# Transformer forward pass with mixed attention branches, 512 tokens, width 1024

A Trainium2 kernel in Tile, and a series of changes to it. Each change is traced through the code, then its result is given.

The kernel runs one forward pass over 512 tokens of width 1024: a first mixer, a convolutional feed-forward block, then further layers with mixers, `swiglu` blocks and gated per-layer terms. Most activations stay in SBUF as [128, 512] tiles, and most matrix products split both operands into a high and a low F32R part that the tensor engine accumulates in PSUM. Python generators that stand for pieces of work are interleaved by a queue, by `merge` and by `beside`, and this fixes the order of the code. `S` gives each tile a tag with a fixed number of slots, kept in `self.slots`, to which the current `phase` adds its own, or the shared tag `T` when `self.slots` has no such tag. Tile derives waits from the tiles' reads and writes, and a new tile of a full tag waits until an older one has had its last use.

## The kernel

This version passes the check below. Parts that the changes do not touch are left out, as marked.

~~~python
import math
from contextlib import ExitStack, contextmanager
import numpy as np
import concourse.bass as bass
import concourse.tile as tile
from concourse import mybir
from concourse.bass import AP
F32 = mybir.dt.float32
F32R = mybir.dt.float32r
BF16 = mybir.dt.bfloat16
I32 = mybir.dt.int32
U32 = mybir.dt.uint32
AF = mybir.ActivationFunctionType
OP = mybir.AluOpType
AX = mybir.AxisListType
P = 128
T = 512
NT = 4
D = 1024
KD = 8
FF = 2816
KF = 22
NEG = -1e30
TAKEN = -3e38
def shape_constants():
# ... lines 26 to 63 left out
    onehot[bucket[ok], np.arange(640)[ok]] = 1
    c["buckets"] = onehot
    c["future"] = np.where(ok, f(0), f(NEG))[None]
    return {k: np.ascontiguousarray(v.astype(f)) for k, v in c.items()}
PASS = 0.2134 / 512
CS, CE, AS, AE, WT = 0.0, 0.85, 0.0, 0.8, 180
FB, SK = {"W": 5, "P": 3}, 1
FS = dict(W=18, G=8, Y=4, A=16)
AO = 8
BO = {"W": 6, "P": 2}
DRAM, DRAM1 = True, True
MBK = {"W": 2, "P1": 3, "P2": 3}
MW, MQ, MV = 10, 8, "hq"
BR = True
BP, LP = {"W": 6, "P": 2}, True
POW, MP = 2, 0
LOW = 200
KEEP = 2
EARLY = 3
LATE = 5.0, 8.0
FF_SLOTS = dict(U=16, S=16, B=16, V4=4)
THIRDS = (0, 1, 2, 3), (4, 5, 6, 7), (8, 9, 10)
BESIDE = 0, 0, 1, 0, 1, 0, 0
BOTH = 0, 0, 3, 0, 2, 0, 0
PLAIN, UP = 3, (4, 6, 8, 10)
MA, MB, YN = 13, 13, 8
RAW, SPL = 3, 3
AHEAD, EVAC, BEHIND = 1000, -1000, 1000
class Work:
    def __init__(self, gen):
        self.gen, self.done = gen, False
class Stream:
    def __init__(self, gen, n, start, end, lane=""):
        self.gen, self.n, self.start, self.end, self.lane = gen, n, start, end, lane
        self.blocked = None
        self.at = 0.0
    def time(self):
        return self.start + (self.end - self.start) * self.at / self.n
class Scale:
    def __init__(self, R=None, r=None):
        self.R, self.r = R, r
class Net:
    def __init__(self, ctx, tc, a):
        self.tc, self.nc, self.a = tc, tc.nc, a
        nc = tc.nc
        pool = lambda **k: ctx.enter_context(tc.tile_pool(**k))
# ... lines 110 to 130 left out
        self.ident = cp.tile([P, P], F32, name="ident")
        nc.sync.dma_start(self.ident, a["ident"])
        self.ones = cp.tile([P, 1], F32, name="ones")
        nc.vector.memset(self.ones, 1.0)
        self.mhalf = cp.tile([P, POW], F32, name="mhalf")
        nc.vector.memset(self.mhalf, -0.5)
        self.halfpi = cp.tile([P, 1], F32, name="halfpi")
        nc.vector.memset(self.halfpi, math.pi / 2)
        self.identb = cp.tile([P, P], BF16, name="identb")
        nc.vector.tensor_copy(self.identb, self.ident)
        self.identr = cp.tile([P, P], F32R, name="identr")
        nc.vector.tensor_copy(self.identr, self.ident)
    def push(self, gen, soon=False):
        w = Work(gen)
        self.queue.insert(1 if soon else len(self.queue), w)
        return w
# ... lines 147 to 163 left out
    def later(self, *items):
        self.late += [(self.clock + t, f) for t, f in items]
    def run_late(self, all=False):
        while self.late and (all or self.clock >= self.late[0][0]):
            self.late[0][1]()
# ... lines 169 to 173 left out
    def result(self, evac, j, p):
        if self.late:
            self.held.append((evac, j, p))
        else:
            evac(j, p)
    def need(self, *works):
        while not all(w.done for w in works):
            self.step()
        if self.held:
            self.run_late(True)
    def drain(self):
        while self.queue:
            self.step()
    def merge(self, streams, total, end):
# ... lines 188 to 193 left out
        while live:
            ready = [s for s in live if s.blocked is None or s.blocked()]
            if not ready:
                self.step()
                continue
            s = min(ready, key=Stream.time)
            if self.queue and self.spent / total * end < s.time():
                self.step()
                continue
            self.lane, tc.cur_priority = s.lane, s.rank
            try:
                s.blocked = next(s.gen)
                s.at += s.blocked is None
            except StopIteration:
                live.remove(s)
            self.lane, s.rank = "", tc.cur_priority
        self.drain()
        tc.cur_priority = max([self.rank] + [s.rank for s in streams])
        self.rank = None
    def nm(self, s):
        self.n += 1
        return f"{s}{self.n}"
    PLACE = {"h": "H", "mix": "H", "xh": "X", "xl": "X", "mh": "X", "ml": "X", "uh": "U", "ul": "U",
             "sxh": "S", "sxl": "S", "wb": "B", "wt4": "V4",
             "qk": "W", "V": "W", "rc": "W", "hq": "Q", "yh": "Y", "yl": "Y", "oh": "Y", "ol": "Y", "gate": "G"}
    SHORT = ("sv", "R", "sq", "g", "u", "hd", "cv", "rows", "out", "lv", "rst", "rt")
    def S(self, name="s", dt=F32):
        tag = self.PLACE.get(name, "T" if name in self.SHORT else "A" + self.lane)
        if tag not in self.slots:
            tag = "T"
        return self.pools[tag].tile([P, T], dt, name=self.nm(name), tag=tag, bufs=self.slots[tag])
    @contextmanager
    def phase(self, banks, **slots):
        pool = lambda **k: self.tc.tile_pool(name=self.nm("ph"), bufs=1, reuse_waits="tile", **k)
        with pool() as p, pool(space=bass.MemoryType.PSUM) as q:
            self.slots.update(slots)
            self.pools.update(dict.fromkeys(slots, p))
            self.banks, self.bank_pool = banks, q
            yield
        for t in slots:
            del self.slots[t], self.pools[t]
    def bank(self, tag, name):
        if tag not in self.banks:
            tag = next(t for t in ("P", "P2", "W") if t in self.banks)
        return self.bank_pool.tile([P, T], F32, name=self.nm(name), tag="b" + tag, bufs=self.banks[tag])
    def ps(self):
        return self.bank("P" + self.lane, "p")
# ... lines 241 to 246 left out
    def pair(self, name):
        return self.Pair([self.S(name) for _ in range(2)])
    def act(self, group, *args, **kw):
        if group != self.group:
            self.group, self.before, self.members = group, self.members, []
            if group == "log":
                with self.after(self.before):
                    self.nc.scalar.preload_act_table_set("natural_log_exp_and_others")
        with self.after(self.before):
            self.members.append(self.nc.scalar.activation(*args, **kw).ins)
    @contextmanager
    def after(self, instructions):
        with ExitStack() as stack:
            for i in instructions[-40:]:
                stack.enter_context(self.tc.issue_after(i))
            yield
    def small(self, n, name="m"):
        return self.tp.tile([P, n], F32, name=self.nm(name), tag=f"t{n}")
    def copy(self, out, in_):
# ... lines 266 to 268 left out
        else:
            self.nc.vector.tensor_copy(out, in_)
    def split(self, src, hi, lo, scale=None):
        nc = self.nc
        if scale is None:
            nc.scalar.activation(hi, src, AF.Copy)
            nc.vector.tensor_tensor(lo, src, hi.bitcast(F32), op=OP.subtract)
        else:
            nc.scalar.activation(hi, src, AF.Copy, scale=scale)
            nc.vector.scalar_tensor_tensor(lo, src, scale, hi.bitcast(F32), op0=OP.mult, op1=OP.subtract)
    def wunit(self, W, k0, nk, segs, rep=1):
# ... lines 280 to 284 left out
        raw = self.rp.tile([P, 1024], F32, name=self.nm("raw"), tag="raw")
# ... lines 286 to 298 left out
        wh = self.wp.tile([P, 1024], F32R, name=self.nm("wh"), tag="wh")
        wl = self.wp.tile([P, 1024], F32R, name=self.nm("wl"), tag="wl")
# ... lines 301 to 312 left out
    def units(self, W, K, segs, rep=1):
        ncol = sum(n for _, n in segs) * rep
        step = max(1, min(K, 1024 // ncol))
        for k0 in range(0, K, step):
            nk = min(step, K - k0)
            yield k0, nk, self.wunit(W, k0, nk, segs, rep)
    def acc(self, out, wh, wl, xh, xl, first, last, swap=False, shared=False):
        mm, tc = self.nc.tensor.matmul, self.tc
        own = tc.cur_priority
# ... lines 322 to 327 left out
        tc.cur_priority = own + 3
    def proj_a(self, W, K, segs, xh, xl, evac, rep=1, m=P, n=T):
        ncol = sum(n for _, n in segs) * rep
        nm = ncol // m
        ps = [self.wps() for _ in range(nm)]
        for k0, nk, (h, l) in self.units(W, K, segs, rep):
            for j in range(nm):
                for k in range(nk):
                    self.acc(ps[j][:m, :n], h[:, k, j * m:(j + 1) * m], l[:, k, j * m:(j + 1) * m],
                             xh[k0 + k], xl[k0 + k], k0 + k == 0, k0 + k == K - 1)
                if k0 + nk == K:
                    self.result(evac, j, ps[j])
                yield nk * 3 * n * PASS
    def proj_b(self, W, K, segs, xh, xl, evac):
# ... lines 342 to 348 left out
        for k0, nk, (h, l) in self.units(W, K, segs):
            for t in range(NT):
                for k in range(nk):
                    s = slice(t * P, (t + 1) * P)
                    self.acc(ps[t], h[:, k], l[:, k], xh[k0 + k][:, s], xl[k0 + k][:, s],
                             k0 + k == 0 and (not shared or t % 2 == 0), k0 + k == K - 1, swap=True, shared=shared)
                if k0 + nk == K:
                    self.result(evac, t, ps[t])
                yield nk * 3 * ncol * PASS
    def half_sums(self, x, after):
        nc, tt = self.nc, self.nc.vector.tensor_tensor
        out = [([], []) for _ in range(4)]
        for g in range(2):
            f = {}
            for k in (2 * g, 2 * g + 1, 2 * g + 4, 2 * g + 5):
                f[k] = self.S("uh")
                with self.after(after):
                    if x.src:
                        nc.scalar.activation(f[k], x.src[k], AF.Copy, scale=x.gain(k))
                    else:
                        tt(f[k], x.hi[k].bitcast(F32), x.lo[k].bitcast(F32), op=OP.add)
            s = [self.S("uh") for _ in range(4)]
            for i in range(2):
                a, b = f[2 * g + i], f[2 * g + i + 4]
                one, two, c = slice(0, 256), slice(256, 512), slice(256 * i, 256 * i + 256)
                tt(s[0][:, c], a[:, two], b[:, two], op=OP.add)
                tt(s[1][:, c], s[0][:, c], a[:, one], op=OP.subtract)
                tt(s[2][:, c], a[:, one], a[:, two], op=OP.subtract)
                tt(s[3][:, c], b[:, one], s[1][:, c], op=OP.subtract)
            for t, (hi, lo) in zip(s, out):
                h, l = self.S("sxh", F32R), self.S("sxl", F32R)
                self.split(t, h, l)
                for y, z in ((hi, h), (lo, l)):
                    y += [z[:, :256], z[:, 256:]]
        return out
    def seven(self, W, c0, x, sums, evac):
        nc, tt = self.nc, self.nc.vector.tensor_tensor
        raw = []
        for k0 in (0, 4):
            t = self.rp.tile([P, 1024], F32, name=self.nm("raw"), tag="raw").rearrange("p (k c) -> p k c", k=4)
            nc.sync.dma_start(t, W[k0 * P:(k0 + 4) * P, c0:c0 + 256].rearrange("(k p) c -> p k c", p=P))
            raw += [t[:, :, :P], t[:, :, P:]]
        b11, b12, b21, b22 = raw
        both = [self.wp.tile([P, 1024], F32R, name=self.nm(n), tag=n) for n in ("wh", "wl")]
        four = lambda t: t.rearrange("p (k c) -> p k c", k=4)
        def minus(a, b):
            t = four(self.S("wt4"))
            tt(t, a, b, op=OP.subtract)
            return t
        def parts(src, at=None):
            if at is None:
                hi, lo = (four(self.S("wb", F32R)) for _ in range(2))
            else:
                hi, lo = (four(t[:, at * T:(at + 1) * T]) for t in both)
            self.split(src, hi, lo)
            return hi, lo
        one, two = slice(0, 256), slice(256, 512)
        cut = lambda k0, c: tuple([t[:, c] for t in y[k0:k0 + 4]] for y in (x.hi, x.lo))
        bank, other = self.wps(), self.wps()
        X, y, z, v = bank[:, one], bank[:, two], other[:, one], other[:, two]
        def product(out, b, a, first=False):
            for k in range(4):
                self.acc(out, b[0][:, k], b[1][:, k], a[0][k], a[1][k], first and k == 0, k == 3, shared=True)
            return 4 * 3 * 256 * PASS
        def keep(p):
            t = self.S("sv")
            nc.scalar.activation(t[:, one], p, AF.Copy)
            return t[:, one]
        t1 = minus(b12, b11)
        B11, T1 = parts(b11, 0), parts(t1)
        t2 = minus(b22, t1)
        T2, B21 = parts(t2), parts(b21, 1)
        T3, B22 = parts(minus(b22, b12)), parts(b22)
        T4 = parts(minus(b21, t2))
        time = product(X, B11, cut(0, one), True)
        p1 = keep(X)
        yield time
        time = product(z, T1, sums[0], True)
        p5 = keep(z)
        yield time
        time = product(y, T2, sums[1])
        tt(y, y, p1, op=OP.add)
        tt(z, y, p5, op=OP.add)
        yield time
        yield product(X, B21, cut(4, one))
        time = product(y, T3, sums[2])
        tt(v, y, p5, op=OP.add)
        yield time
        time = product(z, B22, sums[3])
        evac(1, other)
        yield time
        time = product(y, T4, cut(4, two))
        evac(0, bank)
        yield time
    def beside(self, long, short, at):
        for i, t in enumerate(long):
            yield t
            for _ in range(at[i]):
                yield next(short)
        yield from short
    def columns(self, parts, dma):
        nc = self.nc
        total = sum(ap.shape[0] for _, ap in parts)
        colt = self.cp.tile([P, total], F32, name=self.nm("colt"))
        at = 0
        groups = []
        for key, ap in parts:
            self.cols[key] = colt[:, at:at + ap.shape[0]]
            r = 0
            while r < ap.shape[0]:
                g, o = divmod(at + r, P)
                n = min(P - o, ap.shape[0] - r)
                if g == len(groups):
                    groups.append([])
                groups[g].append((o, ap[r:r + n]))
                r += n
            at += ap.shape[0]
        for g, items in enumerate(groups):
            t = self.S("rows")
            rows = min(P, total - g * P)
            for o, ap in items:
                dma(t[o:o + ap.shape[0], :P], ap)
            p = self.ps()
            nc.tensor.transpose(p[:, :rows], t[:rows, :P], self.ident[:rows, :rows])
            nc.vector.tensor_copy(colt[:, g * P:g * P + rows], p[:, :rows])
    def col(self, key, i=0):
        return self.cols[key][:, i:i + 1]
    class Next:
        def __init__(self, net, gain, scales=(None,)):
            self.net, self.gain, self.scales = net, gain, scales
            self.hi, self.lo = [None] * KD, [None] * KD
            self.acc = [None] * len(scales)
            self.src = [None] * KD
        def add(self, k, t):
            net, nc = self.net, self.net.nc
            self.src[k] = t
            if self.gain is not None:
                self.hi[k], self.lo[k] = net.S("xh", F32R), net.S("xl", F32R)
                net.split(t, self.hi[k], self.lo[k], self.gain(k))
            for i, scale in enumerate(self.scales):
                sq = net.S("sq")
                if scale is None:
                    nc.scalar.activation(sq, t, AF.Square)
                else:
                    nc.scalar.activation(sq, t, AF.Square, scale=scale(k))
                if self.acc[i] is None:
                    self.acc[i] = sq
                else:
                    nc.vector.tensor_tensor(self.acc[i], self.acc[i], sq, op=OP.add)
        def start(self, long=True):
            net = self.net
            def rows():
                self.r = net.rstd(net.token_sums(self.acc)[:, :NT], NT, D)
            def tile():
                self.R = net.broadcast(self.r)[0] if long else net.spread(self.r)
            net.later((LATE[0], rows), (LATE[1], tile))
            return self
    def next_norm(self, key, l=0):
        return self.Next(self, lambda k: self.col(key, 8 * l + k))
    def sumsq(self, tiles, name="sq"):
        nc = self.nc
        acc = None
# ... lines 511 to 542 left out
    def spread(self, r, name="R"):
        nc = self.nc
        hl = self.tp.tile([P, 4], F32R, name=self.nm("rh"), tag="rh"), self.tp.tile([P, 4], F32R, name=self.nm("rl"), tag="rl")
# ... lines 546 to 551 left out
        R = self.S(name)
        nc.scalar.activation(R, p, AF.Copy)
        return R
    def broadcast(self, r):
# ... lines 556 to 561 left out
        d = self.dp.tile([n, P], F32, name=self.nm("rd"))
# ... lines 563 to 581 left out
    def enter(self):
# ... lines 583 to 596 left out
        self.xt = self.dp.tile([KD, P, T], F32, name="xt")
        def keep(k):
            xt.append(self.S("xt"))
            self.copy(xt[k], ps[k])
            nc.sync.dma_start(self.xt[k], xt[k])
# ... lines 602 to 613 left out
        for k in range(KEEP):
            keep(k)
        for i in range(EARLY, 8):
            square(i % 4, i // 4)
        for k in range(KEEP, KD):
            keep(k)
        s2 = self.small(4, "s2")
        v = ss.rearrange("p (t j) -> p t j", j=2)
        nc.vector.tensor_tensor(s2, v[:, :, 0], v[:, :, 1], op=OP.add)
        r = self.rstd(s2, NT, D)
        self.tc.cur_priority = own + 50
        x = Scale(r=r)
        x.hi, x.lo = hi, lo
        def tile():
            x.R = self.broadcast(r)[0] if DRAM1 else self.spread(r)
        self.later((LATE[0], tile))
        return x
    def t5_vectors(self):
        nc, a = self.nc, self.a
        hot = [self.S("hot") for _ in range(2)]
        tab = hot[1][:33, P:P + 8]
        nc.vector.memset(tab[32:], 1.0)
        nc.scalar.dma_start(tab[:32], a["t5_bias"])
        rows = self.dp.tile([8, 640], F32, name="t5rows")
        for t, c0, n in ((hot[0], 0, 512), (hot[1], 512, 128)):
            nc.scalar.dma_start(t[:32, :n], a["buckets"][:, c0:c0 + n])
            nc.scalar.dma_start(t[32:33, :n], a["future"][0:1, c0:c0 + n])
            p = self.ps()
            nc.tensor.matmul(p[:8, :n], tab, t[:33, :n], start=True, stop=True)
            v = self.S("vec")
            nc.vector.tensor_copy(v[:8, :n], p[:8, :n])
            nc.scalar.dma_start(rows[:, c0:c0 + n], v[:8, :n])
        self.vec = []
        for h in range(8):
            d = self.dp.tile([P, 640], F32, name=f"vec{h}")
            self.vec.append(d)
            nc.scalar.dma_start(d, rows[h:h + 1, :].to_broadcast([P, 640]))
    def t5_tile(self, h):
        z = self.S("z")
        v = self.vec[h]
        self.nc.scalar.dma_start(z, AP(v.tensor, v.offset + 127, [[639, P], [1, T]]))
        return z
    def first_consts(self):
        t = self.S("first")
        self.nc.sync.dma_start(t, self.a["first"])
        self.upper = t[:, :P]
        neg = self.S("neg", F32R)
# ... lines 661 to 663 left out
        self.strictb = self.cp.tile([P, P], BF16, name="strictb")
        self.nc.vector.tensor_copy(self.strictb, t[:, 2 * P:3 * P])
        self.causalb = self.cp.tile([P, P], BF16, name="causalb")
        self.nc.vector.tensor_copy(self.causalb, t[:, 3 * P:])
        self.causal = t[:, 3 * P:]
        self.onesq = self.cp.tile([P, P], F32, name="onesq")
# ... lines 670 to 672 left out
        def evac(j, p):
            t = self.S(name)
            if scale == 1.0:
                nc.vector.tensor_tensor(t[:m], p[:m], x.R[:m], op=OP.mult)
            else:
                nc.vector.scalar_tensor_tensor(t[:m], p[:m], scale, x.R[:m], op0=OP.mult, op1=OP.mult)
            out.append(t)
# ... lines 680 to 682 left out
        def evac(j, p):
            t, hi = self.S("qkt"), self.S("qkh", F32R)
            lo = self.S("qkl", F32R)
            if scale == 1.0:
                nc.vector.tensor_tensor(t, p, x.R, op=OP.mult)
            else:
                nc.vector.scalar_tensor_tensor(t, p, scale, x.R, op0=OP.mult, op1=OP.mult)
            self.split(t, hi, lo)
            out.extend(self.stack(hi, lo if keys is None else hi))
            if keys is not None:
                keys.extend(self.stack(lo, lo))
# ... lines 694 to 708 left out
    def softmax_columns(self, mm, add, V, out, masked=False, group="exp", skew=1):
        nc = self.nc
        def weights(h, t, sums):
            n = (t + 1) * P
            p = self.ps()
# ... lines 714 to 750 left out
        def finish(O, sums):
# ... lines 752 to 757 left out
            d = self.dp.tile([8, P], F32, name=self.nm("rd"))
            nc.sync.dma_start(d, t)
            R = self.S("vr")
# ... lines 761 to 789 left out
    def value_parts(self, p, r, name="V"):
# ... lines 791 to 796 left out
        return both
    def heads_in(self, W, c0, x, more=(), extra=None):
        q, k, low, V = [], [], [], []
        def evac(t, p):
            r = x.r[:, t:t + 1]
            if more:
                if t == 0:
                    V.extend(self.pair("V"))
                self.nc.scalar.activation(V[t], p[:, :256], AF.Copy, scale=r)
                extra(t, p[:, 256:])
                return
            V.append(self.value_parts(p, r))
        def values():
            yield from self.proj_b(W, KD, [(c0 + 512, 256), *more], x.hi, x.lo, evac)
        def work():
            yield from self.proj_a(W, KD, [(c0, 256)], x.hi, x.lo, self.stacks(x, 0.125, q))
            yield from self.proj_a(W, KD, [(c0 + 256, 256)], x.hi, x.lo, self.stacks(x, 1.0, k, low))
            if not more:
                yield from values()
# ... lines 816 to 818 left out
    def stick_breaking(self, q, k, low, V, o):
        nc = self.nc
        def packed(s, t):
            return (t[0], t[1][:, :384], t[2][:, :256], t[1][:, 384:])[s]
        for pr in range(2):
            for hh in range(2):
                rows = slice(64 * hh, 64 * hh + 64)
                sp, wt = [None] * NT, [None] * NT
                sph, spl = [self.S("sph", F32R) for _ in range(3)], [self.S("spl", F32R) for _ in range(2)]
                spl.append(sph[2][:, 256:])
                wts = [self.S("wt") for _ in range(3)]
                for s in range(NT - 1, -1, -1):
                    n = T - s * P
                    p = self.ps()
                    keys = slice(s * P, (s + 1) * P)
                    self.dot(p[:, :n], k[2 * pr + hh][:, keys], q[2 * pr + hh][:, s * P:], low[2 * pr + hh][:, keys], swap=True)
                    nc.tensor.matmul(p[:, :P], self.identb, self.strictb, start=False, stop=True, skip_group_check=True)
                    e = self.S("e")
                    nc.scalar.activation(e[:, :n], p[:, :n], AF.Abs)
                    self.act("log", e[:, :n], e[:, :n], AF.Exp, scale=-1.0)
                    self.act("log", e[:, :n], e[:, :n], AF.Ln, bias=self.ones)
                    nc.vector.scalar_tensor_tensor(e[:, :n], p[:, :n], 0.0, e[:, :n], op0=OP.max, op1=OP.add)
                    sp[s] = packed(s, sph), packed(s, spl)
                    self.split(e[:, :n], *sp[s])
                    for j in range(s, NT):
                        w = self.negsuf if j == s else self.negones
                        for x in sp[j]:
                            nc.tensor.matmul(p[:, (j - s) * P:n], w, x, start=False, stop=True,
                                             skip_group_check=True)
                    wt[s] = packed(s, wts)
                    self.act("log", wt[s], p[:, :n], AF.Exp)
                    yield
                if hh == 0:
                    po = self.ps()
                h = pr * 2 + hh
                for s in range(NT):
                    nc.tensor.matmul(po[rows, s * P:], V[s][:, h * 64:(h + 1) * 64], wt[s],
                                     start=s == 0, stop=s == NT - 1, skip_group_check=True)
            a, b = self.S("oh", F32R), self.S("ol", F32R)
            self.split(po, a, b)
            o[0].append(a)
            o[1].append(b)
# ... lines 861 to 881 left out
    def forget_rows(self, c):
# ... lines 883 to 888 left out
        self.sums = self.dp.tile([4, T], F32, name="sums")
# ... lines 890 to 923 left out
            def evac(j, p):
                t = self.S("gate")
                nc.vector.tensor_tensor(t, p, x.R, op=OP.mult)
                G.append(t)
# ... lines 928 to 931 left out
            def evac(j, p):
                m = mp * 4 + j
                if mixed[m] is None:
                    mixed[m] = self.S("mix")
                    nc.vector.scalar_tensor_tensor(mixed[m], G[m], 1.0, p, op0=OP.add, op1=OP.mult)
                else:
                    nc.vector.scalar_tensor_tensor(G[m], G[m], 1.0, p, op0=OP.add, op1=OP.mult)
                    nc.gpsimd.tensor_tensor(mixed[m], mixed[m], G[m], op=OP.add)
            yield from self.proj_a(W, 2, [(mp * 512, 512)], *o, evac)
    def first_mixer(self, x, nxt, keep=None):
        nc, a = self.nc, self.a
        W = a["w_in"][0]
# ... lines 944 to 976 left out
        iq = self.pools["W"].tile([P, 8, 384], F32R, name="iq", tag="iq", bufs=1)
        ik, kl, dk, dl = (self.S(n, F32R) for n in ("qk", "kl", "qk", "qk"))
        sb, *qkv_sb = self.heads_in(W, 0, x, [(2948, 40), (2304, 4)], evac_i)
        queries = self.push(self.proj_a(W, KD, [(2692, 256)], x.hi, x.lo, evac_q))
        sb = self.push(sb())
        G = [[] for _ in range(4)]
        gates = [self.push(self.gate(0, x, G[0]))]
        mb, *qkv_mb = self.heads_in(W, 768, x)
        mb = self.push(mb())
        fx, *qkv_fx = self.heads_in(W, 1536, x)
        fx = self.push(fx())
        self.push(self.proj_a(W, KD, [(2308, 256)], x.hi, x.lo, self.stacks(x, 0.125, dq)))
        ds = self.push(self.proj_a(W, KD, [(2564, 128)], x.hi, x.lo, evac_d))
        mixed = [None] * KD
        value = lambda V: lambda hh, s: V[s][:, hh * P:hh * P + P]
        def ready(i, o, name):
            if keep is not None:
                keep(name, o)
            self.need(gates[i])
            for t in G[i]:
                self.act("exp", t, t, AF.Tanh, scale=0.5)
            self.push(self.branch(i, G[i], o, mixed), soon=True)
            if i < 3:
                gates.append(self.push(self.gate(i + 1, x, G[i + 1])))
        sel = [None] * NT
        def attention():
            self.t5_vectors()
            self.forget_rows(self.forget_sums(index[:, :, 40:]))
            self.need(sb)
            o = [], []
            yield from self.stick_breaking(*qkv_sb, o)
            ready(0, o, "o_sb")
            self.load_columns()
            self.need(mb)
            q, k, low, V = qkv_mb
            z = [self.t5_tile(i) for i in range(4)]
            o = [], []
            yield from self.softmax_columns(self.qk(q, k, low), lambda hh, t: z[hh][:, 384 - P * t:512], value(V), o, skew=SK)
            ready(1, o, "o_mb")
            self.need(fx)
            q, k, low, V = qkv_fx
            cb = [self.forget_tile(i) for i in range(4)]
            o = [], []
            yield from self.softmax_columns(self.qk(q, k, low), lambda hh, t: cb[hh][:, :(t + 1) * P], value(V), o, masked=True, skew=SK)
            ready(2, o, "o_fx")
            self.need(ds)
            z = [self.t5_tile(4 + i) for i in range(4)]
            def add(hh, t):
                zz = z[hh][:, 384 - P * t:512]
                if t == 0:
                    return zz
                n = (t + 1) * P
                s = self.S("zs")
                nc.gpsimd.tensor_tensor(s[:, :n], zz, sel[t][:, :n], op=OP.add)
                return s[:, :n]
            o = [], []
            yield from self.softmax_columns(self.qk(dq, [dk] * 4, [dl] * 4), add,
                                            lambda hh, s: dv[0][:, s * P:(s + 1) * P], o, skew=SK)
            ready(3, o, "o_ds")
# ... lines 1036 to 1052 left out
        return h
    def residual(self, W, K, xh, xl, h, factor=1.0, width=256, nxt=None):
        nc = self.nc
        for c0 in range(0, D, width):
            def evac(j, p, c0=c0):
                t = h[c0 // P + j]
                if factor == 1.0:
                    nc.vector.tensor_tensor(t, t, p, op=OP.add)
                else:
                    nc.vector.scalar_tensor_tensor(t, p, factor, t, op0=OP.mult, op1=OP.add)
                if nxt is not None:
                    nxt.add(c0 // P + j, t)
            yield from self.proj_a(W, K, [(c0, width)], xh, xl, evac)
    def conv_ffn(self, h, norm, nxt):
        nc, a = self.nc, self.a
        with self.phase({"W": 8}, U=44):
            self.conv_hidden(h, norm.start(), nxt)
    def conv_hidden(self, h, x, nxt):
        nc = self.nc
        uh, ul = [], []
        W = self.a["w_up"][0]
        for mp in range(11):
            res = {}
            for part in range(2):
                def evac(j, p, mp=mp, part=part, res=res):
                    m = mp * 2 + j
                    c = part * KF + m
                    t, u = self.S("hd"), self.S("cv")
                    nc.vector.tensor_tensor(t, p, x.R, op=OP.mult)
                    nc.scalar.activation(u, t, AF.Identity, bias=self.col("conv_b", c), scale=self.col("conv_w", 88 + c))
                    nc.vector.scalar_tensor_tensor(u[:, 1:], t[:, :T - 1], self.col("conv_w", 44 + c), u[:, 1:], op0=OP.mult, op1=OP.add)
                    nc.vector.scalar_tensor_tensor(u[:, 2:], t[:, :T - 2], self.col("conv_w", c), u[:, 2:], op0=OP.mult, op1=OP.add)
                    res[part, j] = u
# ... lines 1086 to 1089 left out
            for j in range(2):
# ... lines 1091 to 1095 left out
                uh.append(a)
                ul.append(b)
        self.push(self.residual(self.a["w_down"][0], KF, uh, ul, h, nxt=nxt))
        self.drain()
    def next_between(self):
        c = self.cp.tile([P, 8], F32, name="cc")
        self.nc.vector.tensor_tensor(c, self.cols["norm_final_g"], self.cols["ffn1_norm"][:, :8], op=OP.mult)
        return self.Next(self, lambda k: c[:, k:k + 1], (None, lambda k: self.col("norm_final_g", k)))
    def between(self, h, norm):
        nc = self.nc
        def rows():
            p = self.token_sums(norm.acc)
            r1 = self.rstd(p[:, :NT], NT, D)
            sq = self.small(4, "sq")
            nc.vector.tensor_tensor(sq, r1, r1, op=OP.mult)
            nc.vector.tensor_tensor(sq, p[:, NT:2 * NT], sq, op=OP.mult)
            norm.both = self.small(8, "rr")
            nc.vector.tensor_tensor(norm.both[:, :4], r1, self.rstd(sq, NT, D), op=OP.mult)
            nc.vector.tensor_copy(norm.both[:, 4:], r1)
        def tile():
            norm.R, R1 = self.broadcast(norm.both)
            for k, t in enumerate(h):
                nc.vector.scalar_tensor_tensor(t, t, self.col("norm_final_g", k), R1, op0=OP.mult, op1=OP.mult)
        norm.src = None
        self.later((LATE[0], rows), (LATE[1], tile))
        return norm
    def swiglu(self, h, norm, which, l, nxt):
        with self.phase({"W": 8}, **FF_SLOTS):
            self.swiglu_hidden(h, norm(), which, l, nxt)
    def swiglu_hidden(self, h, x, which, l, nxt):
        nc, a = self.nc, self.a
        Wg, Wu, Wd = (a[f"{which}_w_{n}_2"][l] for n in ("gate", "up", "down"))
        uh, ul = [None] * KF, [None] * KF
        first = []
        def work(mp, sums):
            g = [None] * 2
            def evac_g(j, p):
                g[j] = self.S("g")
                first.append(nc.vector.tensor_tensor(g[j], p, x.R, op=OP.mult).ins)
                self.act("silu", g[j], g[j], AF.Silu)
            def evac_u(j, p):
                u, m = self.S("u"), mp * 2 + j
                nc.vector.tensor_tensor(u, p, x.R, op=OP.mult)
                nc.vector.tensor_tensor(u, u, g[j], op=OP.mult)
                uh[m], ul[m] = self.S("uh", F32R), self.S("ul", F32R)
                self.split(u, uh[m], ul[m])
            up = self.proj_a(Wu, KD, [(mp * 256, 256)], x.hi, x.lo, evac_u)
            at = BESIDE
            if sums and mp in UP:
                up, at = self.seven(Wu, mp * 256, x, sums, evac_u), BOTH
            if sums is None:
                yield from self.proj_a(Wg, KD, [(mp * 256, 256)], x.hi, x.lo, evac_g)
                yield from up
            else:
                yield from self.beside(self.seven(Wg, mp * 256, x, sums, evac_g), up, at)
        sums = None
        for third in THIRDS:
            for mp in third:
                self.push(work(mp, sums))
                self.drain()
                if mp == PLAIN - 2:
                    made = self.half_sums(x, first[:1])
                if mp == PLAIN - 1:
                    sums = made
            k = slice(third[0] * 2, third[-1] * 2 + 2)
            self.push(self.residual(Wd[k.start * P:k.stop * P], k.stop - k.start, uh[k], ul[k], h, 0.5,
                                    nxt=nxt if third is THIRDS[-1] else None))
            self.drain()
    def layer_consts(self):
        t = self.S("layer")
        n = self.a["layer"].shape[1]
        self.nc.sync.dma_start(t[:, :n], self.a["layer"])
        return {"upper": t[:, :128], "inv": t[:, 128:130], "sign": t[:, 130:132]}
    def rope_tables(self, c):
        nc = self.nc
        pi32 = self.S("pos")
        src = self.a["positions_2"]
        ip = self.S("ip", I32)
        nc.scalar.dma_start(ip, src[0:1, :].to_broadcast([P, T]))
        nc.vector.tensor_copy(pi32, ip)
        self.rope = self.dp.tile([4, P, T], F32, name="rope")
        parts = []
        rest = 2 * math.pi
        for bits in (2.0 ** -5, 2.0 ** -13, 2.0 ** -21):
            v = math.floor(rest / bits) * bits
            parts.append(v)
            rest -= v
        parts.append(float(np.float32(rest)))
        magic = 1.5 * 2.0 ** 23
        for i in range(2):
# ... lines 1186 to 1202 left out
    def lower_bounds(self):
# ... lines 1204 to 1207 left out
        for l in range(2):
            self.lb.append(self.cp.tile([P, 4], F32, name=f"lb{l}"))
            self.omlb.append(self.cp.tile([P, 4], F32, name=f"omlb{l}"))
# ... lines 1211 to 1226 left out
    def row(self, ap):
        t = self.S("row")
        self.nc.scalar.dma_start(t[:, :256], ap.unsqueeze(0).to_broadcast([P, 256]))
        return t[:, :256]
    def gated_norm(self, O, gate, gain, centred):
        nc = self.nc
        ms = self.small(16, "gm")
# ... lines 1234 to 1255 left out
        return self.Pair(O)
    def rows_in(self, W, c0, x, name="V", more=(), extra=None):
        nc = self.nc
        out = []
        def evac(t, p):
            if t == 0:
                pair = self.pair(name)
                out.extend(pair)
                out.append(pair.full)
            nc.scalar.activation(out[t], p[:, :256], AF.Copy, scale=x.r[:, t:t + 1])
            if more:
                extra(t, p[:, 256:])
        return self.push(self.proj_b(W, KD, [(c0, 256), *more], x.hi, x.lo, evac)), out
    def tiles_in(self, W, c0, x, m=P, n=256, name="qk", then=None):
        out = []
        make = self.to_tiles(x, 1.0, out, m, name)
        def evac(j, p):
            make(j, p)
            if then:
                then(out[j])
        return self.push(self.proj_a(W, KD, [(c0, n)], x.hi, x.lo, evac, m=m)), out
    def hgrn(self, env, l, c):
# ... lines 1278 to 1284 left out
        for pr in range(2):
            (wf, F), (wq, Q) = env["f"][pr], env["q"][pr]
            self.need(wf, wq)
            K = []
# ... lines 1289 to 1297 left out
            B = []
# ... lines 1299 to 1311 left out
    def hgrn_head(self, h, kk, q, b64, b128, hv_work, Of, masks):
# ... lines 1313 to 1384 left out
        yield
    def rotate(self, t, cos, sin, half, rows, to=None):
        nc = self.nc
        u = self.S("u")
# ... lines 1389 to 1443 left out
    def mla(self, env, l, c):
# ... lines 1445 to 1463 left out
        def evac(j, p):
            mul = nc.vector.scalar_tensor_tensor
            if j == 2:
                mul(turned, p, 96 ** -0.5, Rq, op0=OP.mult, op1=OP.mult)
                return
            for i in range(2):
                rows = slice(64 * i, 64 * i + 64)
                q.append(self.S("mq"))
                mul(q[-1][:64], p[rows], 96 ** -0.5, Rq[rows], op0=OP.mult, op1=OP.mult)
# ... lines 1473 to 1483 left out
        V = []
# ... lines 1485 to 1500 left out
        O = [], []
# ... lines 1502 to 1504 left out
    def spatial(self, env, l, c):
# ... lines 1506 to 1539 left out
        Y = self.pair("Y")
# ... lines 1541 to 1550 left out
        env["yb"] = Y
    def mixer(self, h, l, norm, nxt, keep=None):
        with self.phase(MBK, W=MW, Q=MQ, Y=YN, A1=MA, A2=MB):
            self.mixer_parts(h, l, norm, nxt, keep)
    def mixer_parts(self, h, l, norm, nxt, keep):
        nc, a = self.nc, self.a
        W = a["w_in_2"][l]
# ... lines 1558 to 1577 left out
        env["q"].append(tin(1184, name="hq"))
        def more(at):
            if at == "half":
                turn = self.load_rope(0, "rc"), self.load_rope(1, "rc")
# ... lines 1582 to 1590 left out
        def part(name, y):
# ... lines 1592 to 1597 left out
            if all(n in ready for n in pair):
                rows = tuple(a["w_out_2"][l][256 * "abcd".index(n):][:256] for n in pair)
                hi, lo = ([t for n in pair for t in ready[n][i]] for i in range(2))
                self.push(self.residual(rows, 4, hi, lo, h, nxt=nxt if len(ready) == 4 else None))
        def parts(*names):
            if not c:
                c.update(self.layer_consts())
            for name in names:
                yield from getattr(self, {"a": "mla", "b": "spatial", "c": "hgrn", "d": "retention"}[name])(env, l, c)
                part(name, env.pop("y" + name))
        self.merge([Stream(parts("c", "b"), 42, CS, CE, "1"), Stream(parts("a", "d"), 45, AS, AE, "2")], WT, 1.0)
    def ple(self, h, l, norm, nxt):
        with self.phase(BP, Y=4, A=8):
            self.ple_terms(h, l, norm.start(LP), nxt)
    def ple_in(self, l):
# ... lines 1613 to 1615 left out
        return self.to_ktiles(pin)
    def ple_terms(self, h, l, x, nxt):
        nc, a = self.nc, self.a
        ph, pl = self.ple_in(l)
        for mp in range(4):
            g = []
            def evac_g(j, p, g=g):
                t = self.S("g")
                nc.vector.tensor_tensor(t, p, x.R, op=OP.mult)
                self.act("silu", t, t, AF.Tanh, scale=0.5)
                g.append(t)
# ... lines 1627 to 1633 left out
            self.drain()
    def ple_out(self, h, l, norm, out):
        with self.phase(BO, Y=4, A=AO):
            x = norm.start(False)
# ... lines 1638 to 1642 left out
    def ple_half(self, h, l, x, ph, pl, out, half, before):
        nc = self.nc
        N = T // 2
# ... lines 1646 to 1648 left out
        for mp in range(4):
            g = []
            def evac_g(j, p, g=g):
                t = self.S("g")
                nc.vector.tensor_tensor(t[:, :N], p[:, :N], x.R[:, s], op=OP.mult)
                self.act("silu", t[:, :N], t[:, :N], AF.Tanh, scale=0.5)
                g.append(t)
# ... lines 1656 to 1696 left out
    def load_columns(self):
        a = self.a
        v = lambda ap: ap.rearrange("(n p) -> n p", p=P)
        m = lambda ap: ap.rearrange("l (n p) -> (l n) p", p=P)
        self.columns([
            ("norm_ffn_g", m(a["norm_ffn_g"])), ("norm_final_g", v(a["norm_final_g"])),
            ("ffn1_norm", m(a["ffn1_norm_2"])), ("mix_norm", m(a["mix_norm_2"])), ("ffn2_norm", m(a["ffn2_norm_2"])),
            ("ple_norm", m(a["ple_norm_2"])), ("final_norm", v(a["final_norm_2"])),
            ("conv_b", m(a["conv_b"])), ("conv_w", a["conv_w"][0].rearrange("j (n p) -> (j n) p", p=P)),
            ("mla_q_norm", m(a["mla_q_norm_2"])), ("mla_kv_norm", m(a["mla_kv_norm_2"])),
            ("hg_lb_logits", m(a["hg_lb_logits_2"])), ("sg_b_s", a["sg_b_s_2"].rearrange("l h t -> (l h) t")),
        ], self.nc.sync.dma_start)
# ... lines 1709 to 1729 left out
_INS = [
# ... lines 1731 to 1736 left out
def kernel(**inputs):
# ... lines 1738 to 1743 left out
    for name, v in {**given, **shape_constants()}.items():
        arrays[f"in_{name}_dram"] = v
        aps[name] = nc.dram_tensor(f"in_{name}_dram", v.shape, mybir.dt.from_np(v.dtype), kind="ExternalInput").ap()
    out = nc.dram_tensor("out_0_dram", (1, T, D), F32, kind="ExternalOutput").ap()
# ... lines 1748 to 1752 left out
~~~

## The check

Each version is built for the chip and then run in the instruction-level simulator with its race detector on. The run must end, and the outputs must be finite and agree with the reference within bounds. A version can fail by a data race (a PSUM bank conflict among them), a semaphore race, a deadlock, NaN or inf, wrong values, a read of memory that it has not written, or a refusal by the build. The simulator fills memory that was never written with NaN and refuses most reads of bytes that still belong to an earlier tile. Tile gives a tile its slot at its first write; tiles of one tag take their slots in the order in which the code first writes them, while other ready work may be reordered; a deadlock over slots is found when the kernel is built.

## Change 1, to the kernel above

~~~diff
--- before.py
+++ after.py
@@ -630,24 +630,30 @@
         return x
     def t5_vectors(self):
         nc, a = self.nc, self.a
-        hot = [self.S("hot") for _ in range(2)]
-        tab = hot[1][:33, P:P + 8]
-        nc.vector.memset(tab[32:], 1.0)
-        nc.scalar.dma_start(tab[:32], a["t5_bias"])
-        rows = self.dp.tile([8, 640], F32, name="t5rows")
-        for t, c0, n in ((hot[0], 0, 512), (hot[1], 512, 128)):
-            nc.scalar.dma_start(t[:32, :n], a["buckets"][:, c0:c0 + n])
-            nc.scalar.dma_start(t[32:33, :n], a["future"][0:1, c0:c0 + n])
-            p = self.ps()
-            nc.tensor.matmul(p[:8, :n], tab, t[:33, :n], start=True, stop=True)
-            v = self.S("vec")
-            nc.vector.tensor_copy(v[:8, :n], p[:8, :n])
-            nc.scalar.dma_start(rows[:, c0:c0 + n], v[:8, :n])
+        tab = self.S("tab")
+        nc.scalar.dma_start(tab[:32, :8], a["t5_bias"])
+        th, tl = self.tp.tile([32, 8], F32R, name="tabh"), self.tp.tile([32, 8], F32R, name="tabl")
+        self.split(tab[:32, :8], th, tl)
+        cols = ((0, 512), (512, 128))
+        oh = [self.S("hot") for _ in cols]
+        ng = [self.S("ng") for _ in cols]
+        ohr = []
+        for i, (c0, n) in enumerate(cols):
+            nc.scalar.dma_start(oh[i][:32, :n], a["buckets"][:, c0:c0 + n])
+            ohr.append(self.S("ohr", F32R))
+            nc.scalar.activation(ohr[i][:32, :n], oh[i][:32, :n], AF.Copy)
+            nc.scalar.dma_start(ng[i][:, :n], a["future"][0:1, c0:c0 + n].to_broadcast([P, n]))
         self.vec = []
         for h in range(8):
             d = self.dp.tile([P, 640], F32, name=f"vec{h}")
             self.vec.append(d)
-            nc.scalar.dma_start(d, rows[h:h + 1, :].to_broadcast([P, 640]))
+            for i, (c0, n) in enumerate(cols):
+                p = self.ps()
+                for j, w in enumerate((tl, th)):
+                    nc.tensor.matmul(p[:, :n], w[:, h:h + 1].to_broadcast([32, P]), ohr[i][:32, :n], start=j == 0, stop=j == 1)
+                v = self.S("vec")
+                nc.vector.tensor_tensor(v[:, :n], p[:, :n], ng[i][:, :n], op=OP.add)
+                nc.scalar.dma_start(d[:, c0:c0 + n], v[:, :n])
     def t5_tile(self, h):
         z = self.S("z")
         v = self.vec[h]
~~~

`t5_vectors` now splits the bias table into `tabh` and `tabl`, multiplies each head's broadcast column by `ohr`, adds `ng` on the vector engine, and writes `vec` straight to all 128 rows. Two things are to be checked: whether `ohr` and `ng` keep their slots through all eight heads while `vec` tiles still obtain theirs, and whether the broadcast-column matmuls reproduce bias plus `future` in every row.

The names `tab`, `hot`, `ohr`, `ng` and `vec` are in neither `PLACE` nor `SHORT`, so they share the tag of `sph`, `spl`, `wt` and `e` in `stick_breaking`, which also runs inside `attention`. That function holds three `sph`, two `spl`, two `wt` and one `e` together before the third `wt` is first written, eight slots. Before the head loop at most seven tiles are live; `split` ends `tab`, and the two Copy activations end both `hot`. Four tiles, two `ohr` and two `ng`, stay through the heads. Each `vec` ends with its own DMA into `d`, which waits for nothing later, so 16 `vec` tiles rotate through the remaining slots.

For head `h` the stationary operand repeats column `h` of `tl`, then of `th`, 128 times. Each output row is therefore the sum over 32 buckets of table value times one-hot, the same in all 128 rows. `start=j == 0` overwrites and the second matmul adds, so low plus high restores the table value up to the rounding of the low part. `ng` carries `future` in every row, and the DMAs cover columns 0 to 511 and 512 to 639. Every row of `vec` is bias plus `future`.

Verdict: it passes the check.

Result: the version passed the check.

## Change 2, to the kernel above

~~~diff
--- before.py
+++ after.py
@@ -214,9 +214,8 @@
         self.n += 1
         return f"{s}{self.n}"
     PLACE = {"h": "H", "mix": "H", "xh": "X", "xl": "X", "mh": "X", "ml": "X", "uh": "U", "ul": "U",
-             "sxh": "S", "sxl": "S", "wb": "B", "wt4": "V4",
              "qk": "W", "V": "W", "rc": "W", "hq": "Q", "yh": "Y", "yl": "Y", "oh": "Y", "ol": "Y", "gate": "G"}
-    SHORT = ("sv", "R", "sq", "g", "u", "hd", "cv", "rows", "out", "lv", "rst", "rt")
+    SHORT = ("R", "sq", "g", "u", "hd", "cv", "rows", "out", "lv", "rst", "rt")
     def S(self, name="s", dt=F32):
         tag = self.PLACE.get(name, "T" if name in self.SHORT else "A" + self.lane)
         if tag not in self.slots:
~~~

The tiles `sxh`, `sxl`, `wb`, `wt4` and `sv` lose their entries in `PLACE` and `SHORT`, so `S` picks their tag by its fallback rule. Two things are to be checked: whether the tag that `S` now returns has slots for the sixteen `half_sums` results held across `seven`, and whether `wb`, `wt4` and `sv` can be first written in code order beside `g`, `u` and `R`.

`sxh` is now in neither `PLACE` nor `SHORT`, so `S` forms `A`; `FF_SLOTS` names no `A`, so the tag becomes `T`. `half_sums` makes two groups of four `sxh`/`sxl` pairs, 16 tiles, and every `seven` from block 3 to block 10 reads them all. The depth of `T` is bounded by the kernel above, which fits in SBUF: 52 phase tiles of 2 KiB take 104 KiB, the live `x` and `h` 48 KiB, and `raw`, `wh` and `wl`, three slots of 4 KiB each, 36 KiB. Of about 208 KiB usable (the Trainium skill, SBUF), 20 KiB remain, so `T` has at most ten slots.

The eleventh and twelfth sums, an `sxh` and its `sxl`, belong to `sums[1]`. Their slot must come from an earlier sum, which is held until the `seven` of block 10. That `seven`, like the one of block 3, runs `product(y, T2, sums[1])`, which reads the tiles still without a slot. The circle is closed.

The `wb`, `wt4` and `sv` tiles, and block 2's `g`, are first written later in the same tag, so they queue behind it.

Verdict: it deadlocks.

Result: the version deadlocked.

~~~text
DeadlockException: Deadlock detected!
Tile sxl1687_8051 (needed by I-8053, InstTensorTensor from kernel.py::274) is waiting for a slot of tag 'T' of pool 'sp' (bufs=6); all of that tag's slots are held by R1632_7784, sxh1682_8042, sxh1684_8046, sxh1686_8050, sxl1683_8043, sxl1685_8047.
Tile uh1696_8068 (needed by I-8072, InstTensorTensor from kernel.py::375) is waiting for a slot of tag 'U' of pool 'ph1610' (bufs=16); all of that tag's slots are held by uh1645_7855, uh1648_7874, uh1669_7999, uh1672_8018, uh1680_8032, uh1681_8033, uh1690_8058, uh1691_8060, uh1692_8062, uh1693_8064, uh1694_8066, uh1695_8067, ul1646_7856, ul1649_7875, ul1670_8000, ul1673_8019.
[cut]
~~~

## Change 3, to the kernel above

~~~diff
--- before.py
+++ after.py
@@ -414,30 +414,27 @@
             t = self.S("sv")
             nc.scalar.activation(t[:, one], p, AF.Copy)
             return t[:, one]
+        time = product(X, parts(b11, 0), cut(0, one), True)
+        p1 = keep(X)
         t1 = minus(b12, b11)
-        B11, T1 = parts(b11, 0), parts(t1)
+        yield time
+        time = product(z, parts(t1), sums[0], True)
+        p5 = keep(z)
         t2 = minus(b22, t1)
-        T2, B21 = parts(t2), parts(b21, 1)
-        T3, B22 = parts(minus(b22, b12)), parts(b22)
-        T4 = parts(minus(b21, t2))
-        time = product(X, B11, cut(0, one), True)
-        p1 = keep(X)
         yield time
-        time = product(z, T1, sums[0], True)
-        p5 = keep(z)
-        yield time
-        time = product(y, T2, sums[1])
+        time = product(y, parts(t2), sums[1])
         tt(y, y, p1, op=OP.add)
         tt(z, y, p5, op=OP.add)
         yield time
-        yield product(X, B21, cut(4, one))
-        time = product(y, T3, sums[2])
+        t3, t4 = minus(b22, b12), minus(b21, t2)
+        yield product(X, parts(b21, 1), cut(4, one))
+        time = product(y, parts(t3), sums[2])
         tt(v, y, p5, op=OP.add)
         yield time
-        time = product(z, B22, sums[3])
+        time = product(z, parts(b22), sums[3])
         evac(1, other)
         yield time
-        time = product(y, T4, cut(4, two))
+        time = product(y, parts(t4), cut(4, two))
         evac(0, bank)
         yield time
     def beside(self, long, short, at):
~~~

`seven` now forms each difference and split shortly before the product that uses it, instead of preparing all of them first. Two things are to be checked: whether the `raw` tiles of two `seven` generators interleaved by `beside` are released without a cycle through the order of the `wt4` writes, and whether each product still gets the same operands and finds its PSUM half in the right state.

In block 4, the first in `UP`, `beside` runs two `seven` generators with `BOTH = 0, 0, 3, 0, 2, 0, 0`. The gate emits three products, then the up projection emits three, then the gate goes on. In code order the `wt4` tiles are gate `t1`, gate `t2`, up `t1`, up `t2`, gate `t3`, gate `t4`. `raw` has 3 slots by `RAW, SPL = 3, 3`. The gate holds two: `t3` still reads `b12` in its first, and `parts(b22)` comes later still for its second. The up projection's first `raw` takes the third slot and is held until its own `t3`.

Its second `raw` needs a slot. The earliest to return is the gate's first, after gate `t3`. Gate `t3` is a `wt4` tile and cannot be written before up `t2`. Up `t2` is `minus(b22, t1)`, and `b22` lies in the `raw` tile that has no slot. The circle is closed.

The second place holds: the seven products keep their order and operands, and the `True` products still come first in `bank` and `other`. The build stops on `raw`.

Verdict: it deadlocks.

Result: the version deadlocked.

~~~text
DeadlockException: Deadlock detected!
Tile raw1815_8773 (needed by I-8774, InstDMACopy from kernel.py::389) is waiting for a slot of tag 'raw' of pool 'rp' (bufs=3); all of that tag's slots are held by raw1800_8707, raw1801_8709, raw1814_8771.
If the tiles on a line above must be live at the same time, raise bufs= for their tag or give some of them another tag.
  line 1745, in kernel: with _tile.TileContext(nc) as tc, ExitStack() as ctx:
~~~

## Change 4, to the kernel above

~~~diff
--- before.py
+++ after.py
@@ -84,8 +84,6 @@
 FF_SLOTS = dict(U=16, S=16, B=16, V4=4)
 THIRDS = (0, 1, 2, 3), (4, 5, 6, 7), (8, 9, 10)
 BESIDE = 0, 0, 1, 0, 1, 0, 0
-BOTH = 0, 0, 3, 0, 2, 0, 0
-PLAIN, UP = 3, (4, 6, 8, 10)
 MA, MB, YN = 13, 13, 8
 RAW, SPL = 3, 3
 AHEAD, EVAC, BEHIND = 1000, -1000, 1000
@@ -355,18 +353,14 @@
                 if k0 + nk == K:
                     self.result(evac, t, ps[t])
                 yield nk * 3 * ncol * PASS
-    def half_sums(self, x, after):
+    def half_sums(self, x):
         nc, tt = self.nc, self.nc.vector.tensor_tensor
         out = [([], []) for _ in range(4)]
         for g in range(2):
             f = {}
             for k in (2 * g, 2 * g + 1, 2 * g + 4, 2 * g + 5):
                 f[k] = self.S("uh")
-                with self.after(after):
-                    if x.src:
-                        nc.scalar.activation(f[k], x.src[k], AF.Copy, scale=x.gain(k))
-                    else:
-                        tt(f[k], x.hi[k].bitcast(F32), x.lo[k].bitcast(F32), op=OP.add)
+                tt(f[k], x.hi[k].bitcast(F32), x.lo[k].bitcast(F32), op=OP.add)
             s = [self.S("uh") for _ in range(4)]
             for i in range(2):
                 a, b = f[2 * g + i], f[2 * g + i + 4]
@@ -414,30 +408,27 @@
             t = self.S("sv")
             nc.scalar.activation(t[:, one], p, AF.Copy)
             return t[:, one]
+        time = product(X, parts(b11, 0), cut(0, one), True)
+        p1 = keep(X)
         t1 = minus(b12, b11)
-        B11, T1 = parts(b11, 0), parts(t1)
+        yield time
+        time = product(z, parts(t1), sums[0], True)
+        p5 = keep(z)
         t2 = minus(b22, t1)
-        T2, B21 = parts(t2), parts(b21, 1)
-        T3, B22 = parts(minus(b22, b12)), parts(b22)
-        T4 = parts(minus(b21, t2))
-        time = product(X, B11, cut(0, one), True)
-        p1 = keep(X)
         yield time
-        time = product(z, T1, sums[0], True)
-        p5 = keep(z)
-        yield time
-        time = product(y, T2, sums[1])
+        time = product(y, parts(t2), sums[1])
         tt(y, y, p1, op=OP.add)
         tt(z, y, p5, op=OP.add)
         yield time
-        yield product(X, B21, cut(4, one))
-        time = product(y, T3, sums[2])
+        t3, t4 = minus(b22, b12), minus(b21, t2)
+        yield product(X, parts(b21, 1), cut(4, one))
+        time = product(y, parts(t3), sums[2])
         tt(v, y, p5, op=OP.add)
         yield time
-        time = product(z, B22, sums[3])
+        time = product(z, parts(b22), sums[3])
         evac(1, other)
         yield time
-        time = product(y, T4, cut(4, two))
+        time = product(y, parts(t4), cut(4, two))
         evac(0, bank)
         yield time
     def beside(self, long, short, at):
@@ -478,10 +469,8 @@
             self.net, self.gain, self.scales = net, gain, scales
             self.hi, self.lo = [None] * KD, [None] * KD
             self.acc = [None] * len(scales)
-            self.src = [None] * KD
         def add(self, k, t):
             net, nc = self.net, self.net.nc
-            self.src[k] = t
             if self.gain is not None:
                 self.hi[k], self.lo[k] = net.S("xh", F32R), net.S("xl", F32R)
                 net.split(t, self.hi[k], self.lo[k], self.gain(k))
@@ -1007,6 +996,7 @@
             yield from self.stick_breaking(*qkv_sb, o)
             ready(0, o, "o_sb")
             self.load_columns()
+            self.t5_vectors()
             self.need(mb)
             q, k, low, V = qkv_mb
             z = [self.t5_tile(i) for i in range(4)]
@@ -1116,7 +1106,6 @@
             norm.R, R1 = self.broadcast(norm.both)
             for k, t in enumerate(h):
                 nc.vector.scalar_tensor_tensor(t, t, self.col("norm_final_g", k), R1, op0=OP.mult, op1=OP.mult)
-        norm.src = None
         self.later((LATE[0], rows), (LATE[1], tile))
         return norm
     def swiglu(self, h, norm, which, l, nxt):
@@ -1126,12 +1115,11 @@
         nc, a = self.nc, self.a
         Wg, Wu, Wd = (a[f"{which}_w_{n}_2"][l] for n in ("gate", "up", "down"))
         uh, ul = [None] * KF, [None] * KF
-        first = []
         def work(mp, sums):
             g = [None] * 2
             def evac_g(j, p):
                 g[j] = self.S("g")
-                first.append(nc.vector.tensor_tensor(g[j], p, x.R, op=OP.mult).ins)
+                nc.vector.tensor_tensor(g[j], p, x.R, op=OP.mult)
                 self.act("silu", g[j], g[j], AF.Silu)
             def evac_u(j, p):
                 u, m = self.S("u"), mp * 2 + j
@@ -1140,23 +1128,20 @@
                 uh[m], ul[m] = self.S("uh", F32R), self.S("ul", F32R)
                 self.split(u, uh[m], ul[m])
             up = self.proj_a(Wu, KD, [(mp * 256, 256)], x.hi, x.lo, evac_u)
-            at = BESIDE
-            if sums and mp in UP:
-                up, at = self.seven(Wu, mp * 256, x, sums, evac_u), BOTH
             if sums is None:
                 yield from self.proj_a(Wg, KD, [(mp * 256, 256)], x.hi, x.lo, evac_g)
                 yield from up
             else:
-                yield from self.beside(self.seven(Wg, mp * 256, x, sums, evac_g), up, at)
+                yield from self.beside(self.seven(Wg, mp * 256, x, sums, evac_g), up, BESIDE)
         sums = None
         for third in THIRDS:
             for mp in third:
                 self.push(work(mp, sums))
                 self.drain()
-                if mp == PLAIN - 2:
-                    made = self.half_sums(x, first[:1])
-                if mp == PLAIN - 1:
-                    sums = made
+                if sums is None:
+                    if self.held:
+                        self.run_late(True)
+                    sums = self.half_sums(x)
             k = slice(third[0] * 2, third[-1] * 2 + 2)
             self.push(self.residual(Wd[k.start * P:k.stop * P], k.stop - k.start, uh[k], ul[k], h, 0.5,
                                     nxt=nxt if third is THIRDS[-1] else None))
~~~

`seven` prepares operands just before use and serves only gate projections, `half_sums` runs after the first block from `hi` plus `lo`, and `t5_vectors` is called a second time. Two things are to be checked: whether `raw`, `wt4` and `wb` slots free in order when `beside` interleaves `proj_a`, and whether the second `t5_vectors` call gets its slots and leaves correct `self.vec` contents.

`seven` loads two `raw` tiles and `proj_a` one per unit, in two units; `raw` has 3 slots by `RAW, SPL = 3, 3`. With `BESIDE` the first unit's `raw` comes after the third product and takes the third slot. Only `seven` writes `wt4`, so its four differences follow one another and read `raw` tiles already loaded; `minus(b22, b12)` ends the first of those two and `parts(b22)` the second. The second unit comes after `seven` has ended, so its slot depends on earlier code only. `wb` takes five pairs, 10 of 16 slots, each ended by its product. The 16 sums fill `S` exactly, and `hi` plus `lo` restores the value that `split` divided, up to the rounding of `lo`.

In the second `t5_vectors`, `hot` and `vec` use the tag of the four `z` tiles that follow and live together. The call needs two `hot` and one `vec`, three slots, ended by matmuls and DMAs of the call itself. Every `t5_tile` stands after it and reads the second `self.vec`, computed from the same inputs. The first eight DRAM tiles have no reader and end with their own write.

Verdict: it passes the check.

Result: the version passed the check.

## Change 5, on top of change 4

~~~diff
--- before.py
+++ after.py
@@ -996,7 +996,6 @@
             yield from self.stick_breaking(*qkv_sb, o)
             ready(0, o, "o_sb")
             self.load_columns()
-            self.t5_vectors()
             self.need(mb)
             q, k, low, V = qkv_mb
             z = [self.t5_tile(i) for i in range(4)]
@@ -1109,7 +1108,7 @@
         self.later((LATE[0], rows), (LATE[1], tile))
         return norm
     def swiglu(self, h, norm, which, l, nxt):
-        with self.phase({"W": 8}, **FF_SLOTS):
+        with self.phase({"W": 8}, U=44):
             self.swiglu_hidden(h, norm(), which, l, nxt)
     def swiglu_hidden(self, h, x, which, l, nxt):
         nc, a = self.nc, self.a
~~~

The second `t5_vectors` call is removed, and the `swiglu` phase declares only `U=44` in place of the `U`, `S`, `B` and `V4` slots. Two things are to be checked: whether the tag that `sxh`, `sxl`, `wb` and `wt4` now fall to has slots for everything live during `seven`, and whether the remaining `t5_vectors` call fills `self.vec` before every `t5_tile` read.

`PLACE` still sends `sxh` and `sxl` to `S`, `wb` to `B` and `wt4` to `V4`, but the phase declares only `U`, so `S` returns `T` for all of them. The depth of `T` is set outside the phase and is unchanged. In the version it starts from, the phase took 104 KiB for 52 tiles, the live `x` and `h` 48 KiB, and `raw`, `wh` and `wl`, three slots of 4 KiB each, 36 KiB. About 208 KiB are usable (the Trainium skill, SBUF), so at most 20 KiB, ten slots, belong to `T`. The 44 slots of `U` serve `uh` and `ul` only.

`half_sums`, called after block 0, needs 16 tiles of `T` at once, since each `seven` of blocks 1 to 10 reads all four sums. The eleventh and twelfth, an `sxh` and its `sxl`, wait for a slot held by an earlier sum. That sum is released after block 10, whose `parts(t2)` product reads `sums[1]`, the very tiles that wait. Nothing can move.

The second place holds: `attention` begins with `self.t5_vectors()`, before both groups of `t5_tile` loads.

Verdict: it deadlocks.

Result: the version deadlocked.

~~~text
DeadlockException: Deadlock detected!
Tile sxl1663_7907 (needed by I-7909, InstTensorTensor from kernel.py::273) is waiting for a slot of tag 'T' of pool 'sp' (bufs=6); all of that tag's slots are held by R1632_7784, sxh1658_7898, sxh1660_7902, sxh1662_7906, sxl1659_7899, sxl1661_7903.
Tile raw1721_8165 (needed by I-8166, InstDMACopy from kernel.py::383) is waiting for a slot of tag 'raw' of pool 'rp' (bufs=3); all of that tag's slots are held by raw1682_7950, raw1683_7952, raw1720_8163.
Tile wh1722_8167 (needed by I-8171, InstActivation from kernel.py::272) is waiting for a slot of tag 'wh' of pool 'wp' (bufs=3); all of that tag's slots are held by wh1684_7954, wh1699_8018, wh1712_8121.
If the tiles on a line above must be live at the same time, raise bufs= for their tag or give some of them another tag.
[cut]
~~~

## Change 6, on top of change 1

~~~diff
--- before.py
+++ after.py
@@ -81,11 +81,6 @@
 KEEP = 2
 EARLY = 3
 LATE = 5.0, 8.0
-FF_SLOTS = dict(U=16, S=16, B=16, V4=4)
-THIRDS = (0, 1, 2, 3), (4, 5, 6, 7), (8, 9, 10)
-BESIDE = 0, 0, 1, 0, 1, 0, 0
-BOTH = 0, 0, 3, 0, 2, 0, 0
-PLAIN, UP = 3, (4, 6, 8, 10)
 MA, MB, YN = 13, 13, 8
 RAW, SPL = 3, 3
 AHEAD, EVAC, BEHIND = 1000, -1000, 1000
@@ -214,9 +209,8 @@
         self.n += 1
         return f"{s}{self.n}"
     PLACE = {"h": "H", "mix": "H", "xh": "X", "xl": "X", "mh": "X", "ml": "X", "uh": "U", "ul": "U",
-             "sxh": "S", "sxl": "S", "wb": "B", "wt4": "V4",
              "qk": "W", "V": "W", "rc": "W", "hq": "Q", "yh": "Y", "yl": "Y", "oh": "Y", "ol": "Y", "gate": "G"}
-    SHORT = ("sv", "R", "sq", "g", "u", "hd", "cv", "rows", "out", "lv", "rst", "rt")
+    SHORT = ("R", "sq", "g", "u", "hd", "cv", "rows", "out", "lv", "rst", "rt")
     def S(self, name="s", dt=F32):
         tag = self.PLACE.get(name, "T" if name in self.SHORT else "A" + self.lane)
         if tag not in self.slots:
@@ -478,10 +472,8 @@
             self.net, self.gain, self.scales = net, gain, scales
             self.hi, self.lo = [None] * KD, [None] * KD
             self.acc = [None] * len(scales)
-            self.src = [None] * KD
         def add(self, k, t):
             net, nc = self.net, self.net.nc
-            self.src[k] = t
             if self.gain is not None:
                 self.hi[k], self.lo[k] = net.S("xh", F32R), net.S("xl", F32R)
                 net.split(t, self.hi[k], self.lo[k], self.gain(k))
@@ -1006,13 +998,13 @@
                 gates.append(self.push(self.gate(i + 1, x, G[i + 1])))
         sel = [None] * NT
         def attention():
-            self.t5_vectors()
             self.forget_rows(self.forget_sums(index[:, :, 40:]))
             self.need(sb)
             o = [], []
             yield from self.stick_breaking(*qkv_sb, o)
             ready(0, o, "o_sb")
             self.load_columns()
+            self.t5_vectors()
             self.need(mb)
             q, k, low, V = qkv_mb
             z = [self.t5_tile(i) for i in range(4)]
@@ -1122,51 +1114,35 @@
             norm.R, R1 = self.broadcast(norm.both)
             for k, t in enumerate(h):
                 nc.vector.scalar_tensor_tensor(t, t, self.col("norm_final_g", k), R1, op0=OP.mult, op1=OP.mult)
-        norm.src = None
         self.later((LATE[0], rows), (LATE[1], tile))
         return norm
     def swiglu(self, h, norm, which, l, nxt):
-        with self.phase({"W": 8}, **FF_SLOTS):
+        with self.phase({"W": 8}, U=44):
             self.swiglu_hidden(h, norm(), which, l, nxt)
     def swiglu_hidden(self, h, x, which, l, nxt):
         nc, a = self.nc, self.a
         Wg, Wu, Wd = (a[f"{which}_w_{n}_2"][l] for n in ("gate", "up", "down"))
-        uh, ul = [None] * KF, [None] * KF
-        first = []
-        def work(mp, sums):
-            g = [None] * 2
-            def evac_g(j, p):
-                g[j] = self.S("g")
-                first.append(nc.vector.tensor_tensor(g[j], p, x.R, op=OP.mult).ins)
-                self.act("silu", g[j], g[j], AF.Silu)
-            def evac_u(j, p):
-                u, m = self.S("u"), mp * 2 + j
+        uh, ul = [], []
+        for mp in range(11):
+            g = []
+            def evac_g(j, p, g=g):
+                t = self.S("g")
+                nc.vector.tensor_tensor(t, p, x.R, op=OP.mult)
+                self.act("silu", t, t, AF.Silu)
+                g.append(t)
+            def evac_u(j, p, g=g):
+                u = self.S("u")
                 nc.vector.tensor_tensor(u, p, x.R, op=OP.mult)
                 nc.vector.tensor_tensor(u, u, g[j], op=OP.mult)
-                uh[m], ul[m] = self.S("uh", F32R), self.S("ul", F32R)
-                self.split(u, uh[m], ul[m])
-            up = self.proj_a(Wu, KD, [(mp * 256, 256)], x.hi, x.lo, evac_u)
-            at = BESIDE
-            if sums and mp in UP:
-                up, at = self.seven(Wu, mp * 256, x, sums, evac_u), BOTH
-            if sums is None:
-                yield from self.proj_a(Wg, KD, [(mp * 256, 256)], x.hi, x.lo, evac_g)
-                yield from up
-            else:
-                yield from self.beside(self.seven(Wg, mp * 256, x, sums, evac_g), up, at)
-        sums = None
-        for third in THIRDS:
-            for mp in third:
-                self.push(work(mp, sums))
-                self.drain()
-                if mp == PLAIN - 2:
-                    made = self.half_sums(x, first[:1])
-                if mp == PLAIN - 1:
-                    sums = made
-            k = slice(third[0] * 2, third[-1] * 2 + 2)
-            self.push(self.residual(Wd[k.start * P:k.stop * P], k.stop - k.start, uh[k], ul[k], h, 0.5,
-                                    nxt=nxt if third is THIRDS[-1] else None))
+                hi, lo = self.S("uh", F32R), self.S("ul", F32R)
+                self.split(u, hi, lo)
+                uh.append(hi)
+                ul.append(lo)
+            self.push(self.proj_a(Wg, KD, [(mp * 256, 256)], x.hi, x.lo, evac_g))
+            self.push(self.proj_a(Wu, KD, [(mp * 256, 256)], x.hi, x.lo, evac_u))
             self.drain()
+        self.push(self.residual(Wd, KF, uh, ul, h, 0.5, nxt=nxt))
+        self.drain()
     def layer_consts(self):
         t = self.S("layer")
         n = self.a["layer"].shape[1]
~~~

`swiglu_hidden` becomes plain gate and up projections with one full-width `residual`, its phase declares `U=44`, and `t5_vectors` moves after `load_columns`. Two things are to be checked: whether `t5_vectors` at its new place obtains slots beside the live attention tiles and precedes every `t5_tile`, and whether all `uh` and `ul` tiles fit in `U` until `residual` reads them, with `g[j]` filled before `evac_u`.

`load_columns` and `t5_vectors` follow the whole of `stick_breaking`, whose last `(pr, hh)` round held three `sph`, two `spl`, two `wt` and one `e` together in the tag that `tab`, `hot`, `ohr`, `ng` and `vec` use. Their last readers are matmuls and the `split` of `e`, emitted earlier, so at least eight slots come back. The call has at most seven tiles live before its head loop, then four held and rotating `vec` tiles, each ended by its DMA into `d`. Both groups of `t5_tile` calls stand below it, and the loads depend on those DMAs through `self.vec`.

In `swiglu_hidden` 11 blocks make two `uh` and two `ul` each, 44 tiles, and `U=44` holds exactly that. `residual` takes all 22 pairs in each of its four column blocks and is pushed after the last block is drained, so no `uh` or `ul` must give way early. Per block the gate projection is pushed before the up projection; `evac_g` appends `g[0]`, then `g[1]`, and `evac_u` multiplies by `g[j]` after the Silu on that tile. The removed constants and `src` had no user outside `half_sums`, which is now uncalled, and the replaced lines.

Verdict: it passes the check.

Result: the version passed the check.

## Change 7, on top of change 4

~~~diff
--- before.py
+++ after.py
@@ -212,9 +212,8 @@
         self.n += 1
         return f"{s}{self.n}"
     PLACE = {"h": "H", "mix": "H", "xh": "X", "xl": "X", "mh": "X", "ml": "X", "uh": "U", "ul": "U",
-             "sxh": "S", "sxl": "S", "wb": "B", "wt4": "V4",
              "qk": "W", "V": "W", "rc": "W", "hq": "Q", "yh": "Y", "yl": "Y", "oh": "Y", "ol": "Y", "gate": "G"}
-    SHORT = ("sv", "R", "sq", "g", "u", "hd", "cv", "rows", "out", "lv", "rst", "rt")
+    SHORT = ("R", "sq", "g", "u", "hd", "cv", "rows", "out", "lv", "rst", "rt")
     def S(self, name="s", dt=F32):
         tag = self.PLACE.get(name, "T" if name in self.SHORT else "A" + self.lane)
         if tag not in self.slots:
@@ -996,7 +995,6 @@
             yield from self.stick_breaking(*qkv_sb, o)
             ready(0, o, "o_sb")
             self.load_columns()
-            self.t5_vectors()
             self.need(mb)
             q, k, low, V = qkv_mb
             z = [self.t5_tile(i) for i in range(4)]
~~~

The entries for `sxh`, `sxl`, `wb`, `wt4` and `sv` leave `PLACE` and `SHORT`, and the second `t5_vectors` call is removed. Two things are to be checked: whether the tag chosen by `S` for these names can hold the `half_sums` results together with the tiles `seven` needs, and whether the one remaining `t5_vectors` call supplies `self.vec` for both groups of `t5_tile` loads.

Without their entries, `sxh` and `sxl` get the name `A` in `S`, since `self.lane` is empty here. The `swiglu` phase adds `U`, `S`, `B` and `V4` and no `A`, so the tag becomes `T`. The version it starts from bounds that tag: 104 KiB of phase tiles, 48 KiB for 16 live `x` parts and 8 `h`, and 36 KiB for `raw`, `wh` and `wl`, three slots of 4 KiB each. About 208 KiB are usable (the Trainium skill, SBUF), which leaves 20 KiB, ten tiles of 2 KiB.

`half_sums` runs after block 0 and writes 16 tiles that blocks 1 to 10 all read. Even if ten are placed, the next pair, `sxh` and `sxl` of `sums[1]`, needs a slot. Every sum keeps its slot until the `seven` of block 10, and the `seven` of block 1 already cannot form its third product without `sums[1]`. So no slot returns, and the `wb`, `wt4`, `sv` and `g` tiles queue behind in `T`.

The second place holds: the call that opens `attention` fills `self.vec` before both groups of `t5_tile` loads.

Verdict: it deadlocks.

Result: the version deadlocked.

~~~text
DeadlockException: Deadlock detected!
Tile sxl1663_7907 (needed by I-7909, InstTensorTensor from kernel.py::272) is waiting for a slot of tag 'T' of pool 'sp' (bufs=6); all of that tag's slots are held by R1632_7784, sxh1658_7898, sxh1660_7902, sxh1662_7906, sxl1659_7899, sxl1661_7903.
Tile raw1721_8165 (needed by I-8166, InstDMACopy from kernel.py::382) is waiting for a slot of tag 'raw' of pool 'rp' (bufs=3); all of that tag's slots are held by raw1682_7950, raw1683_7952, raw1720_8163.
Tile wh1722_8167 (needed by I-8171, InstActivation from kernel.py::271) is waiting for a slot of tag 'wh' of pool 'wp' (bufs=3); all of that tag's slots are held by wh1684_7954, wh1699_8018, wh1712_8121.
If the tiles on a line above must be live at the same time, raise bufs= for their tag or give some of them another tag.
[cut]
~~~
